# A change to a kernel

A Trainium2 kernel in raw Bass. Each change is traced through the code before it is run; then its result is given, and at the end why.

## The inputs

From the reference program:

~~~python
D_MODEL = 1024
BATCH = 1
SEQ = 512
DEPTH = 1
DEC_BATCH = 1
DEC_SEQ = 64
PAST_LEN = 1024
CHUNK = 64
N_META = 16
POOL_W = D_MODEL // 2
POOL_WINDOWS = (2, 4, 8, 16)
N_POOL_GROUPS = len(POOL_WINDOWS)
POOL_GC = POOL_W // N_POOL_GROUPS
POOL_STATE = max(POOL_WINDOWS) - 1
SB_HEADS = 8
SB_HEAD_DIM = 64
ATTN_W = SB_HEADS * SB_HEAD_DIM
QBLOCK = 128
D_FF = 4 * D_MODEL
IN_W = POOL_W + 3 * ATTN_W + 2 * D_MODEL
LN_EPS = 1e-5
ALPHA = (2.0 * DEPTH) ** 0.25
BETA_INIT = (8.0 * DEPTH) ** -0.25
SB_SCALE = SB_HEAD_DIM ** -0.5
kernel_name = "hybrid_pool_stickbreak_streaming_step"
_drawn_inputs = setup_inputs
def setup_inputs(seed: int = 0) -> dict:
    key = jax.random.key(seed)
    ks = jax.random.split(key, 24)
    def nrm(k, shape, scale):
        return jax.random.normal(k, shape, jnp.float32) * scale
    return {
        "x_prompt": nrm(ks[0], (BATCH, SEQ, D_MODEL), 1.0),
        "x_sample": nrm(ks[1], (DEC_BATCH, DEC_SEQ, D_MODEL), 1.0),
        "cache_k": nrm(ks[2], (DEPTH, DEC_BATCH, PAST_LEN, SB_HEADS, SB_HEAD_DIM), 1.0),
        "cache_v": nrm(ks[3], (DEPTH, DEC_BATCH, PAST_LEN, SB_HEADS, SB_HEAD_DIM), 1.0),
        "state_pool": nrm(ks[4], (DEPTH, DEC_BATCH, POOL_STATE, POOL_W), 1.0),
        "meta": nrm(ks[5], (N_META, D_MODEL), 1.0),
        "ln_in_g": 1.0 + nrm(ks[6], (D_MODEL,), 0.05),
        "ln_in_b": nrm(ks[7], (D_MODEL,), 0.02),
        "w_in": nrm(ks[8], (DEPTH, D_MODEL, IN_W), D_MODEL ** -0.5),
        "b_in": nrm(ks[9], (DEPTH, IN_W), 0.02),
        "w_pool_grp": nrm(ks[10], (DEPTH, N_POOL_GROUPS, POOL_GC, POOL_GC), POOL_GC ** -0.5),
        "pool_scale": 1.0 + nrm(ks[11], (DEPTH, POOL_W), 0.1),
        "w_br_pool": nrm(ks[12], (DEPTH, POOL_W, D_MODEL), POOL_W ** -0.5 * BETA_INIT),
        "w_br_attn": nrm(ks[13], (DEPTH, ATTN_W, D_MODEL), ATTN_W ** -0.5 * BETA_INIT),
        "w_out": nrm(ks[14], (DEPTH, D_MODEL, D_MODEL), D_MODEL ** -0.5 * BETA_INIT),
        "b_out": nrm(ks[15], (DEPTH, D_MODEL), 0.02),
        "ln1_g": 1.0 + nrm(ks[16], (DEPTH, D_MODEL), 0.05),
        "ln1_b": nrm(ks[17], (DEPTH, D_MODEL), 0.02),
        "w_mlp1": nrm(ks[18], (DEPTH, D_MODEL, D_FF), D_MODEL ** -0.5 * BETA_INIT),
        "b_mlp1": nrm(ks[19], (DEPTH, D_FF), 0.02),
        "w_mlp2": nrm(ks[20], (DEPTH, D_FF, D_MODEL), D_FF ** -0.5 * BETA_INIT),
        "b_mlp2": nrm(ks[21], (DEPTH, D_MODEL), 0.02),
        "ln2_g": 1.0 + nrm(ks[22], (DEPTH, D_MODEL), 0.05),
        "ln2_b": nrm(ks[23], (DEPTH, D_MODEL), 0.02),
    }
def setup_inputs(seed=0):
    import zlib
    import numpy as np
    out = dict(_drawn_inputs(seed))
    spreads = {}
    factors = {'cache_k': 8.0,
     'cache_v': 3.957,
     'state_pool': 4.142,
     'ln_in_b': 2.737,
     'pool_scale': 3.919,
     'b_out': 3.435,
     'ln1_b': 2.84,
     'b_mlp1': 6.828,
     'b_mlp2': 3.356,
     'ln2_b': 2.912}
    for name, (base, spread) in spreads.items():
        noise = np.random.default_rng([zlib.crc32(name.encode()), seed]).standard_normal(out[name].shape)
        drawn = base * np.exp(spread * noise) if base else spread * noise
        out[name] = __import__('jax').numpy.asarray(drawn.astype(out[name].dtype))
    for name, factor in factors.items():
        out[name] = (out[name] * factor).astype(out[name].dtype)
    return out
~~~

## The kernel

This version passes the check below. Parts that the changes do not touch are left out, as marked.

~~~python
from contextlib import ExitStack
import concourse.bass as bass
from concourse import mybir
F32 = mybir.dt.float32
F32R = mybir.dt.float32r
BF16 = mybir.dt.bfloat16
ALU = mybir.AluOpType
ACT = mybir.ActivationFunctionType
P = 128
D_MODEL, META, SEQ, DEC, PAST = 1024, 16, 512, 64, 1024
HEADS, HD = 8, 64
ATTN_W, POOL_W, D_FF = HEADS * HD, 512, 4096
POOL_WINDOWS = (2, 4, 8, 16)
STATE = max(POOL_WINDOWS) - 1
T = META + SEQ + DEC
TA = SEQ + DEC
HT, HA = T // 2, TA // 2
KC = D_MODEL // P
PAIRS = HEADS // 2
ALPHA = 2.0 ** 0.25
SB_SCALE = HD ** -0.5
LN_EPS = 1e-5
NEG = -1.0e30
# ... lines 24 to 30 stand in the diff
N_K, N_Q, N_U, N_GATE, N_BR, N_OUT = 0, 4, 8, 12, 28, 36
N_MLP1, N_MLP2 = (44, 68), (60, 84)
FH = D_FF // P // 2
V_BIN, V_PSCALE, V_BOUT = 0, 32, 36
V_LNIN_G, V_LNIN_B, V_LN1_G, V_LN1_B, V_LN2_G, V_LN2_B = 44, 52, 60, 68, 76, 84
V_B1, V_B2, V_COUNT = 92, 124, 132
C_U, C_Q, C_K, C_GATE = 0, 4, 8, 16
QS = [max(0, P * b - META) for b in range(5)]
QW = [SEQ - q for q in QS]
OFF = [sum(QW[:b]) for b in range(5)]
ZP = sum(QW)
ZS = 3 * BANK
# ... lines 43 to 48 stand in the diff
    at = 0
    while at < n:
        w = min(n - at, BANK - (dst + at) % BANK)
        yield dst + at, at, w
        at += w
def encoder_step(nc, x, wstream, vecs_d, bv_d, kc_d, vc_d, state_d, wpool_d, y_out, k_out, v_out, s_out):
    with ExitStack() as ctx:
# ... lines 56 to 58 left out
        def sem(name):
            return ctx.enter_context(nc.semaphore(name))
        raw = sb("raw", [RAW, UNIT], F32, 0)
        whi = sb("whi", [SPLIT, UNIT], F32R, 4096)
        wlo = sb("wlo", [SPLIT, UNIT], F32R, 6144)
        h_hi = sb("h_hi", [KC, T], F32R, 8192)
        h_lo = sb("h_lo", [KC, T], F32R, 12928)
        bv = sb("bv", [ATTN_W], F32, 17664)
# ... lines 67 to 81 left out
        gates = sb("gates", [2, KC, TA], F32, A0)
        k_t = sb("k_t", [PAIRS, T], F32, A0 + 9216)
        q_t = sb("q_t", [HEADS, TA], F32, A0 + 11584)
        v_t = sb("v_t", [5, ATTN_W], F32, A0 + 16192)
        attn_hi = sb("attn_hi", [PAIRS, TA], F32R, A0 + 18752)
        attn_lo = sb("attn_lo", [PAIRS, TA], F32R, A0 + 21056)
        u_t = sb("u_t", [4, UT], F32, A0 + 23360)
# ... lines 89 to 94 left out
        pool_hi = sb("pool_hi", [4, TA], F32R, A0 + 9216)
        pool_lo = sb("pool_lo", [4, TA], F32R, A0 + 11520)
        mix_hi = sb("mix_hi", [KC, TA], F32R, A0 + 13824)
        mix_lo = sb("mix_lo", [KC, TA], F32R, A0 + 23360)
        br_a = sb("br_a", [2, HA], F32, A0 + 29000)
        br_b = sb("br_b", [2, HA], F32, A0 + 29576)
# ... lines 101 to 105 left out
        xo = ctx.enter_context(nc.psum_tensor("xo", [P, 2, BANK], F32))
        lin = ctx.enter_context(nc.psum_tensor("lin", [P, 2, BANK], F32))
        small = ctx.enter_context(nc.psum_tensor("small", [P, BANK], F32))
        zf = z[:, :, :].rearrange("p b n -> p (b n)")
        vecs_in, bv_in, wpool_in = sem("vecs_in"), sem("bv_in"), sem("wpool_in")
        kc_in, vc_in, state_in = sem("kc_in"), sem("vc_in"), sem("state_in")
        x_in = [sem(f"x_in{k}") for k in range(KC)]
        unit_in = [sem(f"unit_in{s}") for s in range(RAW)]
        hi_split, lo_split = sem("hi_split"), sem("lo_split")
        half_done, unit_done = sem("half_done"), sem("unit_done")
        bank_free = [sem("bank_free0"), sem("bank_free1")]
        made, consts = sem("made"), sem("consts")
        q_zero, bq8_done = sem("q_zero"), sem("bq8_done")
        v_ready, k_stored, v_stored, s_stored, y_stored = (
            sem("v_ready"), sem("k_stored"), sem("v_stored"), sem("s_stored"), sem("y_stored"))
        qk_done, abs_done, expn_done, ln_done, sp_done = (
            sem("qk_done"), sem("abs_done"), sem("expn_done"), sem("ln_done"), sem("sp_done"))
        sphi_done, splo_done, later_done, tri_done, w_done, pv_done = (
            sem("sphi_done"), sem("splo_done"), sem("later_done"), sem("tri_done"), sem("w_done"), sem("pv_done"))
        attn_hi_done, attn_lo_done = sem("attn_hi_done"), sem("attn_lo_done")
        win_done, ust_done, pooled = sem("win_done"), sem("ust_done"), sem("pooled")
        pool_mm, pool_scaled, pool_hi_done, pool_lo_done = (
            sem("pool_mm"), sem("pool_scaled"), sem("pool_hi_done"), sem("pool_lo_done"))
        sig_done, br_gated, br_summed, mix_hi_done, mix_lo_done = (
            sem("sig_done"), sem("br_gated"), sem("br_summed"), sem("mix_hi_done"), sem("mix_lo_done"))
# ... lines 131 to 133 left out
        class Norm:
            def __init__(self, name, width, r_at, tmp_at, g, b, col):
# ... lines 136 to 141 left out
                self.s = {s: sem(f"{name}_{s}") for s in (
                    "row", "part", "shift_mm", "shift", "d", "sq", "sum", "sumsq", "sums_mm", "step",
                    "var", "std", "rstd", "centred", "scaled", "hi", "affine", "lo", "mm")}
        ln_in = Norm("ln_in", T, 18752, 23488, V_LNIN_G, V_LNIN_B, 0)
        ln1 = Norm("ln1", TA, 0, 4608, V_LN1_G, V_LN1_B, META)
        ln2 = Norm("ln2", TA, 0, 23040, V_LN2_G, V_LN2_B, META)
# ... lines 148 to 153 stand in the diff
        def _(sp):
            def load_unit(q4, j, first=False):
                if not first:
                    sp.wait_ge(lo_split, (q4 - 1) * RAW + j + 1)
                sp.dma_start(raw[:, j, :], wstream[q4 * RAW + j]).then_inc(unit_in[j], 16)
            for k in range(KC):
# ... lines 160 to 162 left out
            sp.dma_start(bv[:, :], bv_d).then_inc(bv_in, 16)
# ... lines 164 to 172 left out
            for k in range(KC):
                sp.wait_ge(ln2.s["hi"], k + 1)
                sp.dma_start(y_out[:, k, :], ln2.r[:, k, :]).then_inc(y_stored, 16)
            sp.wait_ge(y_stored, 16 * KC)
            sp.wait_ge(k_stored, 16)
# ... lines 178 to 180 left out
        def _(pe):
            def split_ready(q4, j):
                pe.wait_ge(lo_split, 4 * q4 + j + 1)
            def product(out, j, k, hi, lo, first, last):
                w_h, w_l = whi[:, j % SPLIT, bass.ts(k, P)], wlo[:, j % SPLIT, bass.ts(k, P)]
                pe.matmul(out, w_h, hi, start=first, stop=False)
                pe.matmul(out, w_h, lo, start=False, stop=False)
                return pe.matmul(out, w_l, hi, start=False, stop=last)
            def linear(q4, j, n, hi, lo, col, hw, chunk0=0, chunk_ready=None, part=(True, True)):
                split_ready(q4, j)
                opens, closes = part
                def free(h):
                    if opens and not (isinstance(n, int) and n == 0):
                        pe.wait_ge(bank_free[h], n)
                def mm(h, k):
                    c = slice(col + h * hw, col + (h + 1) * hw)
                    return product(lin[:, h, 0:hw], j, k, hi[:, chunk0 + k, c], lo[:, chunk0 + k, c],
                                   opens and k == 0, closes and k == KC - 1)
                if chunk_ready is None:
                    for h in range(2):
                        free(h)
                        for k in range(KC):
                            last = mm(h, k)
                        if h == 0 and closes:
                            last.then_inc(half_done, 1)
                    last.then_inc(unit_done, 1)
                else:
                    free(0)
                    free(1)
                    for k in range(KC):
                        chunk_ready(k)
                        for h in range(2):
                            last = mm(h, k)
                            if h == 0 and k == KC - 1 and closes:
                                last.then_inc(half_done, 1)
                    last.then_inc(unit_done, 1)
# ... lines 217 to 223 left out
            def norm_sums(ln):
                pe.wait_ge(ln.s["sum"], KC)
                sum_halves(xo, ln.sum[:, 0, :], ln)
                pe.wait_ge(ln.s["sumsq"], KC)
# ... lines 228 to 232 left out
            for k in range(KC):
                pe.wait_ge(ln_in.s["d"], k + 1)
                for h in range(2):
                    last = pe.matmul(xo[:, h, 0:HT], neg1[:, :], ln_in.d[:, k % 2, h * HT:(h + 1) * HT],
                                     start=(k == 0), stop=(k == KC - 1))
                last.then_inc(ln_in.s["mm"], 1)
            pe.wait_ge(ln_in.s["sumsq"], KC)
            sum_halves(z, ln_in.sumsq[:, 0, :], ln_in).then_inc(ln_in.s["sums_mm"], 1)
# ... lines 241 to 265 stand in the diff
                    pe.wait_ge(made, 8)
                    pe.wait_ge(consts, 1)
                else:
                    pe.wait_ge(w_done, 2 * i)
                if i < 3:
                    for pos, b in enumerate(SAMPLE_BLOCKS[i]):
                        for p in range(PAIRS):
                            keys = k_t[:, p, TAIL:T] if b == 8 else kcache[:, p, bass.ts(b, P)]
                            last = pe.matmul(z[:, pos, bass.ts(p, P)], keys, q_t[:, 2 * p:2 * p + 2, SEQ:TA],
# ... lines 275 to 294 left out
            def subtract(dst, stationary, src, n):
# ... lines 296 to 300 left out
            def suffix_sums(i):
                pe.wait_ge(splo_done, 2 * i + 2)
                if i < 3:
                    if i:
                        pe.wait_ge(later_done, (2, 5)[i - 1])
                    for pos in range(3):
                        last = subtract(pos * BANK, tri_r, pos * BANK, BANK)
                        for before in range(pos):
                            last = subtract(pos * BANK, neg1_r, before * BANK, BANK)
                        if i:
                            last = pe.matmul(z[:, pos, :], neg1[:, :], later[:, i - 1, :],
                                             start=False, stop=True, skip_group_check=True)
                else:
                    for b in range(5):
                        last = subtract(OFF[b], tri_r, OFF[b], QW[b])
                        for c in range(b + 1, 5):
                            last = subtract(OFF[b] + QS[c] - QS[b], neg1_r, OFF[c], QW[c])
                last.then_inc(tri_done, 1)
            def weighted_values(i):
# ... lines 320 to 331 left out
                else:
                    h = i - 3
                    if h >= 2:
                        pe.wait_ge(attn_lo_done, 2 + h - 1)
# ... lines 336 to 342 left out
            def pool_group(s):
                pe.wait_ge(pooled, 1)
                pe.wait_ge(wpool_in, 16)
                pe.wait_ge(attn_lo_done, 2)
                if s:
                    pe.wait_ge(pool_scaled, s)
                if s < 4:
                    pe.matmul(small[:, :], wpool[:, s, :], u_t[:, s, META:UP], start=True, stop=True)\
                        .then_inc(pool_mm, 1)
                else:
                    for g in range(4):
# ... lines 354 to 394 stand in the diff
                if m == 1:
                    pe.wait_ge(ln1.s["row"], 1)
                    norm_shift(ln1)
            norm_sums(ln1)
            for s in range(2):
                if s == 0:
                    linear(U_MLP1[0] // 4, 0, N_MLP1[0], h_hi, h_lo, META, HA,
                           chunk_ready=lambda k: pe.wait_ge(ln1.s["lo"], k + 1))
# ... lines 403 to 423 left out
        def _(act):
            def apart():
                act.wait_ge(consts, 1)
            def split(q4, j):
                act.wait_ge(unit_in[j], 16 * (q4 + 1))
                if not (isinstance(q4, int) and 4 * q4 + j < SPLIT):
                    act.wait_ge(unit_done, 4 * q4 + j - 1)
                nc.scalar.activation(whi[:, j % SPLIT, :], raw[:, j, :], ACT.Copy).then_inc(hi_split, 1)
            def split_next(q4, j):
                split(q4 + (j + 1) // 4, (j + 1) % 4)
# ... lines 434 to 446 left out
            def affine(ln, k):
                act.wait_ge(ln.s["scaled"], k + 1)
                out = ln.r[:, k, :] if ln is ln2 else h_hi[:, k, ln.col:T]
                nc.scalar.activation(out, ln.r[:, k, :], ACT.Identity, bias=vec(ln.b + k),
                                     scale=vec(ln.g + k)).then_inc(ln.s["hi"], 1)
# ... lines 452 to 455 left out
            nc.scalar.activation(neg1_r[:, :], neg1[:, :], ACT.Copy).then_inc(consts, 1)
            for k in range(KC):
                square_chunk(ln_in, k, k % 2)
            split(0, 0)
            root(ln_in)
            act.wait_ge(vecs_in, 16)
            for k in range(KC):
                affine(ln_in, k)
            for m in range(4):
                split_next(0, m)
# ... lines 466 to 477 stand in the diff
                    last = nc.scalar.activation(q_t[rows, 2 * m + e, 0:HA], lin[rows, 0, 0:HA], ACT.Identity,
                                                bias=bq8[rows, m:m + 1], scale=SB_SCALE)
                last.then_inc(bank_free[0], 1)
            use_tables(EXP_AND_LN)
            def softplus_tail(i):
                act.wait_ge(qk_done, i + 1)
                n = (ZS if i < 3 else ZP) // 2
                pieces = [slice(c * n, (c + 1) * n) for c in range(2)]
# ... lines 486 to 495 left out
            def softplus_hi(i):
                n = (ZS if i < 3 else ZP) // 2
                for c in range(2):
                    act.wait_ge(sp_done, 2 * i + c + 1)
                    nc.scalar.activation(sp_hi[:, c * n:(c + 1) * n], sa[:, c * n:(c + 1) * n], ACT.Copy)\
                        .then_inc(sphi_done, 1)
            def weights(i):
                act.wait_ge(tri_done, i + 1)
                n = ZS if i < 3 else ZP
                for a, b in ((0, BANK), (BANK, n)):
                    nc.scalar.activation(sa[:, a:b], zf[:, a:b], ACT.Exp).then_inc(w_done, 1)
            def head_out_hi(i):
                if i < 2:
                    return
                act.wait_ge(pv_done, i + 1)
                if i == 2:
                    for e in range(2):
                        rows = slice(64 * e, 64 * e + 64)
                        src = small[rows, :].rearrange("p (c n) -> p c n", c=PAIRS)[:, :, 64 * e:64 * e + 64]
                        nc.scalar.activation(attn_hi[rows, :, SEQ:TA], src, ACT.Copy).then_inc(attn_hi_done, 1)
                else:
                    h = i - 3
# ... lines 518 to 525 stand in the diff
                                         bias=vec(V_BIN + C_U + m)).then_inc(bank_free[0], 1)
                else:
                    m = u - U_GATE
# ... lines 529 to 568 stand in the diff
                nc.scalar.activation(ln1.r[:, m, 0:HA], lin[:, 0, 0:HA], ACT.Identity,
                                     bias=vec(V_BOUT + m)).then_inc(bank_free[0], 1)
                act.wait_ge(unit_done, U_OUT + m + 1)
                nc.scalar.activation(ln1.r[:, m, HA:TA], lin[:, 1, 0:HA], ACT.Identity,
                                     bias=vec(V_BOUT + m)).then_inc(bank_free[1], 1)
# ... lines 574 to 580 left out
            def hidden(s, it):
                nc.scalar.activation(b1_now[:, :], vecs[:, bass.ds(V_B1 + FH * s + 4 * it, 4)], ACT.Copy)\
                    .then_inc(b1_loaded, 1)
                for j in range(4):
# ... lines 585 to 588 left out
                    for h in range(2):
                        if h == 0:
                            if not (s == 0 and isinstance(c, int) and c == 0):
                                act.wait_ge(f_lo_done, 2 * (FH * s + c))
                            act.wait_ge(half_done, N_MLP1[s] + c + 1)
                        else:
                            act.wait_ge(unit_done, U_MLP1[s] + c + 1)
                        nc.scalar.activation(relu_t[:, h, :], lin[:, h, 0:HA], ACT.Relu,
                                             bias=b1_now[:, j:j + 1]).then_inc(bank_free[h], 1)
                        act.wait_ge(bank_free[h], N_MLP1[s] + c + 1)
# ... lines 599 to 640 left out
        def _(dve):
            tt = nc.vector.tensor_tensor
            def split(q4, j):
                dve.wait_ge(hi_split, 4 * q4 + j + 1)
                tt(wlo[:, j % SPLIT, :], raw[:, j, :], whi[:, j % SPLIT, :].bitcast(F32), ALU.subtract)\
                    .then_inc(lo_split, 1)
            def split_next(q4, j):
                split(q4 + (j + 1) // 4, (j + 1) % 4)
# ... lines 649 to 662 left out
            def normalise(ln):
                s, n = ln.s, ln.w
                dve.wait_ge(s["sums_mm"], 1)
                ts = nc.vector.tensor_scalar
# ... lines 667 to 682 left out
                dve.wait_ge(s["centred"], KC)
                for k in range(KC):
                    tt(ln.r[:, k, :], ln.r[:, k, :], ln.rstd[:, 0, :], ALU.mult).then_inc(s["scaled"], 1)
# ... lines 686 to 689 left out
            def norm_lo(ln, k):
                dve.wait_ge(ln.s["affine"], k + 1)
                dve.wait_ge(ln.s["hi"], k + 1)
                tt(h_lo[:, k, ln.col:T], ln.d[:, k % 2, :], h_hi[:, k, ln.col:T].bitcast(F32), ALU.subtract)\
                    .then_inc(ln.s["lo"], 1)
# ... lines 695 to 713 left out
            nc.vector.tensor_scalar(bq8[:, :], vecs[:, V_BIN + C_Q:V_BIN + C_Q + 4], SB_SCALE, None, ALU.mult)\
                .then_inc(bq8_done, 1)
            def add_bias(out, src, col, freed=None):
                op = nc.vector.tensor_scalar(out, src, vec(col), None, ALU.add)
                if freed is not None:
                    op.then_inc(freed, 1)
            for m in range(4):
# ... lines 721 to 736 stand in the diff
                    last = nc.vector.tensor_scalar(q_t[rows, 2 * m + e, HA:TA], lin[rows, 1, 0:HA],
                                                   vecs[rows, V_BIN + C_Q + m:V_BIN + C_Q + m + 1], SB_SCALE,
                                                   ALU.add, ALU.mult)
                last.then_inc(bank_free[1], 1)
            def softplus(i):
                n = (ZS if i < 3 else ZP) // 2
                for c in range(2):
                    cols = slice(c * n, (c + 1) * n)
                    dve.wait_ge(ln_done, 2 * i + c + 1)
                    nc.vector.scalar_tensor_tensor(out=sa[:, cols], in0=zf[:, cols], scalar=0.0, in1=sa[:, cols],
                                                   op0=ALU.max, op1=ALU.add).then_inc(sp_done, 1)
            def add_later(i):
# ... lines 749 to 755 left out
                tt(acc, terms[0], terms[1], ALU.add).then_inc(later_done, 1)
                for t in terms[2:]:
                    done += 1
                    dve.wait_ge(later_done, done)
                    tt(acc, acc, t, ALU.add).then_inc(later_done, 1)
            def softplus_lo(i):
                n = (ZS if i < 3 else ZP) // 2
                for c in range(2):
                    cols = slice(c * n, (c + 1) * n)
                    dve.wait_ge(sphi_done, 2 * i + c + 1)
                    tt(sp_lo[:, cols], sa[:, cols], sp_hi[:, cols].bitcast(F32), ALU.subtract)\
                        .then_inc(splo_done, 1)
            def head_out_lo(i):
                if i == 2:
                    for e in range(2):
                        rows = slice(64 * e, 64 * e + 64)
                        dve.wait_ge(attn_hi_done, e + 1)
                        src = small[rows, :].rearrange("p (c n) -> p c n", c=PAIRS)[:, :, 64 * e:64 * e + 64]
                        tt(attn_lo[rows, :, SEQ:TA], src, attn_hi[rows, :, SEQ:TA].bitcast(F32), ALU.subtract)\
                            .then_inc(attn_lo_done, 1)
                elif i > 2:
                    h = i - 3
                    rows = slice(64 * (h % 2), 64 * (h % 2) + 64)
# ... lines 779 to 785 stand in the diff
                    add_bias(u_t[:, m, HT:UP], lin[:, 1, 0:UP - HT], V_BIN + C_U + m)
                    add_bias(u_t[:, m, UP + STATE:UT], lin[:, 1, UP - HT:HT], V_BIN + C_U + m, bank_free[1])
# ... lines 788 to 793 stand in the diff
                    nc.vector.tensor_scalar(u_t[:, s, META:UP], small[:, :], vec(V_PSCALE + s), None, ALU.mult)\
                        .then_inc(pool_scaled, 1)
                else:
                    for g in range(4):
# ... lines 798 to 845 stand in the diff
                    stt(out=ln.r[:, bass.ds(m, 1), :], in0=part[:, bass.ds(m, 1), META:T].bitcast(F32),
                        scalar=ALPHA, in1=ln.r[:, bass.ds(m, 1), :], op0=ALU.mult, op1=ALU.add).then_inc(done, 1)
                    dve.wait_ge(done, m + 1)
            for m in range(8):
                split_next(U_OUT // 4 + m // 4, m % 4)
                dve.wait_ge(bank_free[0], N_OUT + m + 1)
                dve.wait_ge(bank_free[1], N_OUT + m + 1)
# ... lines 853 to 860 left out
            def hidden(s, it):
                for j in range(4):
                    c = 4 * it + j
                    split_next(U_MLP1[s] // 4 + it, j)
                    for h in range(2):
                        dve.wait_ge(bank_free[h], N_MLP1[s] + c + 1)
                        tt(relu_sq[:, h, :], relu_t[:, h, :], relu_t[:, h, :], ALU.mult).then_inc(f_sq_done, 1)
                        dve.wait_ge(f_sq_done, 2 * (FH * s + c) + h + 1)
                        dve.wait_ge(f_hi_done, 2 * (FH * s + c) + h + 1)
                        cols = slice(h * HA, (h + 1) * HA)
                        tt(f_lo[:, bass.ds(c, 1), cols], relu_sq[:, h:h + 1, :],
                           f_hi[:, bass.ds(c, 1), cols].bitcast(F32), ALU.subtract).then_inc(f_lo_done, 1)
            for s in range(2):
# ... lines 874 to 877 left out
                if s == 0:
                    with dve.Fori(0, 4) as it:
                        for j in range(4):
                            m = 2 * it + j // 2
                            split_next(U_MLP2[0] // 4 + it, j)
                            if j % 2:
                                dve.wait_ge(bank_free[0], N_MLP2[0] + m + 1)
                                dve.wait_ge(bank_free[1], N_MLP2[0] + m + 1)
# ... lines 886 to 892 left out
                else:
                    dve.wait_ge(ln2.s["part"], 2 * KC)
                    U4 = U_MLP2[1] // 4
                    def pair(it, first=False, final=False):
                        for j in range(4):
# ... lines 898 to 900 left out
                            if j % 2:
                                for h in range(2):
# ... lines 903 to 906 left out
                                    cols = slice(h * HA, (h + 1) * HA)
# ... lines 908 to 929 left out
        def _(pool):
# ... lines 931 to 980 left out
            for g, w in enumerate(POOL_WINDOWS):
                src, reach = u_t[:, g, :], 1
                while reach < w:
# ... lines 984 to 988 left out
                    src, reach = dst, 2 * reach
# ... lines 990 to 995 left out
                last = nc.gpsimd.tensor_tensor(u_t[:, g, META:UT], src[:, META:UT], u_t[:, g, META:UT],
# ... lines 997 to 1003 left out
            def add_chunk(ln, k, par):
                first = isinstance(k, int) and k == 0
                for t, acc, src in (("d", ln.sum, ln.d), ("sq", ln.sumsq, ln.sq)):
                    done = ln.s["sum"] if t == "d" else ln.s["sumsq"]
                    pool.wait_ge(ln.s[t], k + 1)
                    if first:
                        nc.gpsimd.tensor_copy(acc[:, 0, :], src[:, par, :]).then_inc(done, 1)
# ... lines 1011 to 1019 left out
def kernel(**inputs):
# ... lines 1021 to 1023 left out
    def units(w):
        n = w.shape[1] // P
        return w.reshape(w.shape[0] // P, P, n, P).transpose(2, 1, 0, 3).reshape(n, P, -1)
    a = {n: np.asarray(v) for n, v in inputs.items()}
    w_in = a["w_in"][0]
    w_u, w_q, w_k, w_v = (w_in[:, i * 512:(i + 1) * 512] for i in range(4))
# ... lines 1030 to 1036 stand in the diff
    cols = [a["b_in"][0], a["pool_scale"][0], a["b_out"][0], a["ln_in_g"], a["ln_in_b"], a["ln1_g"][0],
            a["ln1_b"][0], a["ln2_g"][0], a["ln2_b"][0], a["b_mlp1"][0], a["b_mlp2"][0]]
    arrays = {
        "x_t": np.concatenate([a["meta"], a["x_prompt"][0], a["x_sample"][0]]).T.reshape(KC, P, T),
        "w_stream": stream,
        "vecs": np.concatenate([c.reshape(-1, P) for c in cols]).T,
        "b_v": np.broadcast_to(a["b_in"][0][1536:2048], (P, ATTN_W)),
        "k_cache": a["cache_k"].reshape(PAST, PAIRS, P).transpose(2, 1, 0),
        "v_cache": a["cache_v"].reshape(PAST // P, P, ATTN_W).transpose(1, 0, 2),
# ... lines 1046 to 1061 left out
~~~

## The check

Each version is built for the chip and then run in the instruction-level simulator with its race detector on. The run must end, and the outputs must be finite and agree with the reference within bounds. A version can fail by a data race, a semaphore race, a deadlock, NaN or inf, wrong values, a read of memory that it has not written, or a refusal by the build. The simulator fills memory that was never written with NaN and refuses most reads of bytes that still belong to an earlier tile.

## Change 1, to the kernel above

~~~diff
--- before.py
+++ after.py
@@ -24,7 +24,7 @@
 BANK = 512
 EXP_AND_LN, SIGMOIDS = 6, 2
 UNIT = KC * P
-U_K, U_V, U_Q, U_U, U_GATE, U_BR, U_OUT = 0, 4, 8, 12, 16, 32, 40
+U_K, U_Q, U_V, U_U, U_GATE, U_BR, U_OUT = 0, 4, 8, 12, 16, 32, 40
 U_MLP1, U_MLP2 = (48, 80), (64, 96)
 UNITS = 112
 RAW, SPLIT = 4, 2
@@ -43,6 +43,10 @@
 TAIL = T - P
 SAMPLE_BLOCKS = [(8, 7, 6), (5, 4, 3), (2, 1, 0)]
 ITEMS = 3 + HEADS
+_halves = [(u, h) for u in range(U_U, U_BR) for h in range(2)]
+BEFORE = [_halves[4 * i - 2:4 * i + 1] for i in range(1, ITEMS - 1)]
+BEFORE = [[]] + BEFORE + [_halves[-2:]]
+AFTER = [_halves[:2]] + [_halves[4 * i + 1:4 * i + 2] for i in range(1, ITEMS - 1)] + [[]]
 UP = META + SEQ
 UT = UP + STATE + DEC
 def bank_pieces(dst, n):
@@ -148,6 +152,8 @@
         block = ctx.enter_context(nc.Block())
         def vec(col):
             return vecs[:, bass.ds(col, 1)]
+        def v_bank(t):
+            return xo[:, t, :] if t < 2 else lin[:, t - 2, :] if t < 4 else small[:, :]
         def both(t, w):
             return t.rearrange("p (b n) -> p b n", b=2)
         @block.sync
@@ -241,25 +247,38 @@
             for m in range(4):
                 linear(0, m, N_K + m, h_hi, h_lo, 0, HT,
                        chunk_ready=(lambda k: pe.wait_ge(ln_in.s["lo"], k + 1)) if m == 0 else None)
-            for j in range(4):
-                split_ready(1, j)
-                for c in range(2):
-                    k = 2 * j + c
-                    m_h = whi[:, j % SPLIT, bass.ts(c, ATTN_W)]
-                    m_l = wlo[:, j % SPLIT, bass.ts(c, ATTN_W)]
-                    for t in range(5):
-                        t0 = min(t * P, TAIL)
-                        out = z[:, t, :] if t < 3 else xo[:, t - 3, :]
-                        hi, lo = h_hi[:, k, t0:t0 + P], h_lo[:, k, t0:t0 + P]
-                        pe.matmul(out, hi, m_h, start=(k == 0), stop=False)
-                        pe.matmul(out, hi, m_l, start=False, stop=False)
-                        last = pe.matmul(out, lo, m_h, start=False, stop=(k == KC - 1))
-                last.then_inc(unit_done, 1)
             for m in range(4):
-                linear(2, m, N_Q + m, h_hi, h_lo, META, HA)
+                linear(1, m, N_Q + m, h_hi, h_lo, META, HA)
+            def values():
+                for j in range(4):
+                    split_ready(2, j)
+                    for c in range(2):
+                        k = 2 * j + c
+                        m_h = whi[:, j % SPLIT, bass.ts(c, ATTN_W)]
+                        m_l = wlo[:, j % SPLIT, bass.ts(c, ATTN_W)]
+                        for t in range(5):
+                            t0 = min(t * P, TAIL)
+                            hi, lo = h_hi[:, k, t0:t0 + P], h_lo[:, k, t0:t0 + P]
+                            pe.matmul(v_bank(t), hi, m_h, start=(k == 0), stop=False)
+                            pe.matmul(v_bank(t), hi, m_l, start=False, stop=False)
+                            last = pe.matmul(v_bank(t), lo, m_h, start=False, stop=(k == KC - 1))
+                    last.then_inc(unit_done, 1)
+            def linear_half(u, h):
+                if u < U_GATE:
+                    n, col, hw = N_U + u - U_U, 0, HT
+                else:
+                    n, col, hw = N_GATE + u - U_GATE, META, HA
+                if h == 0:
+                    split_ready(u // 4, u % 4)
+                if u == U_U:
+                    pe.wait_ge(v_ready, 5)
+                pe.wait_ge(bank_free[h], n)
+                c = slice(col + h * hw, col + (h + 1) * hw)
+                for k in range(KC):
+                    last = product(lin[:, h, 0:hw], u, k, h_hi[:, k, c], h_lo[:, k, c], k == 0, k == KC - 1)
+                last.then_inc(half_done if h == 0 else unit_done, 1)
             def scores(i):
                 if i == 0:
-                    pe.wait_ge(v_ready, 5)
                     pe.wait_ge(bank_free[0], N_Q + 4)
                     pe.wait_ge(bank_free[1], N_Q + 4)
                     pe.wait_ge(kc_in, 16)
@@ -354,41 +373,47 @@
                         last = pe.matmul(small[:, bass.ts(g, DEC)], wpool[:, g, :], u_t[:, g, UP + STATE:UT],
                                          start=(g == 0), stop=True, skip_group_check=True)
                     last.then_inc(pool_mm, 1)
+            def branch_pool(m, h):
+                if h == 0:
+                    split_ready(U_BR // 4 + m // 4, m % 4)
+                pe.wait_ge(bank_free[h], N_BR + m)
+                for k in range(4):
+                    product(lin[:, h, 0:HA], m, k, pool_hi[:, k, h * HA:(h + 1) * HA],
+                            pool_lo[:, k, h * HA:(h + 1) * HA], k == 0, k == 3)
+            def branch_attn(m, h):
+                for k in range(4):
+                    if m == 0 and h == 0 and k == 3:
+                        pe.wait_ge(attn_lo_done, 2 + HEADS)
+                    last = product(xo[:, h, 0:HA], m, 4 + k, attn_hi[:, k, h * HA:(h + 1) * HA],
+                                   attn_lo[:, k, h * HA:(h + 1) * HA], k == 0, k == 3)
+                last.then_inc(half_done if h == 0 else unit_done, 1)
             for i in range(ITEMS):
-                units = [U_U + 2 * i, U_U + 2 * i + 1] if i < 2 else []
-                if i >= 3:
-                    units = [U_GATE + 2 * (i - 3), U_GATE + 2 * (i - 3) + 1]
                 scores(i)
-                for step in range(2):
-                    if units:
-                        u = units[step]
-                        if u < U_GATE:
-                            linear(u // 4, u % 4, N_U + u - U_U, h_hi, h_lo, 0, HT)
-                        else:
-                            linear(u // 4, u % 4, N_GATE + u - U_GATE, h_hi, h_lo, META, HA)
-                    if step == 0:
-                        suffix_sums(i)
+                if i == 0:
+                    values()
+                for u, h in BEFORE[i]:
+                    linear_half(u, h)
+                if i == ITEMS - 2:
+                    pool_group(3)
+                suffix_sums(i)
+                for u, h in AFTER[i]:
+                    linear_half(u, h)
+                if i == ITEMS - 1:
+                    pe.wait_ge(pool_lo_done, 2)
+                    branch_pool(0, 0)
+                    branch_pool(0, 1)
                 weighted_values(i)
-                if i - 3 >= 3:
-                    pool_group(i - 6)
-            def branches(q4, j, n):
-                split_ready(q4, j)
+                if ITEMS - 5 <= i <= ITEMS - 3:
+                    pool_group(i - (ITEMS - 5))
+                if i == ITEMS - 2:
+                    pool_group(4)
+            pe.wait_ge(attn_lo_done, 2 + HEADS - 1)
+            branch_attn(0, 0)
+            branch_attn(0, 1)
+            for m in range(1, 8):
                 for h in range(2):
-                    pe.wait_ge(bank_free[h], n)
-                    c = slice(h * HA, (h + 1) * HA)
-                    for k in range(4):
-                        product(lin[:, h, 0:HA], j, k, pool_hi[:, k, c], pool_lo[:, k, c], k == 0, k == 3)
-                    for k in range(4):
-                        last = product(xo[:, h, 0:HA], j, 4 + k, attn_hi[:, k, c], attn_lo[:, k, c],
-                                       k == 0, k == 3)
-                    if h == 0:
-                        last.then_inc(half_done, 1)
-                last.then_inc(unit_done, 1)
-            pe.wait_ge(pool_lo_done, 2)
-            pe.wait_ge(attn_lo_done, 2 + HEADS)
-            with pe.Fori(0, 2) as it:
-                for j in range(4):
-                    branches(U_BR // 4 + it, j, N_BR + 4 * it + j)
+                    branch_pool(m, h)
+                    branch_attn(m, h)
             for m in range(8):
                 linear(U_OUT // 4 + m // 4, m % 4, N_OUT + m, mix_hi, mix_lo, 0, HA,
                        chunk_ready=(lambda k: pe.wait_ge(mix_lo_done, 2 * k + 2)) if m == 0 else None)
@@ -466,12 +491,10 @@
                 act.wait_ge(half_done, N_K + m + 1)
                 nc.scalar.activation(k_t[:, m, 0:HT], lin[:, 0, 0:HT], ACT.Identity,
                                      bias=vec(V_BIN + C_K + m)).then_inc(bank_free[0], 1)
-            for j in range(4):
-                split_next(1, j)
             act.wait_ge(bq8_done, 1)
             act.wait_ge(q_zero, 1)
             for m in range(4):
-                split_next(2, m)
+                split_next(1, m)
                 act.wait_ge(half_done, N_Q + m + 1)
                 for e in range(2):
                     rows = slice(64 * e, 64 * e + 64)
@@ -518,8 +541,10 @@
                     rows = slice(64 * (h % 2), 64 * (h % 2) + 64)
                     nc.scalar.activation(attn_hi[rows, h // 2, 0:SEQ], xo[rows, h % 2, :], ACT.Copy)\
                         .then_inc(attn_hi_done, 1)
-            def unit_between(u):
-                if u < U_GATE:
+            def after_half(u, h):
+                if h:
+                    split((u + 2) // 4, (u + 2) % 4)
+                elif u < U_GATE:
                     m = u - U_U
                     act.wait_ge(half_done, N_U + m + 1)
                     nc.scalar.activation(u_t[:, m, 0:HT], lin[:, 0, 0:HT], ACT.Identity,
@@ -529,40 +554,42 @@
                     act.wait_ge(half_done, N_GATE + m + 1)
                     nc.scalar.activation(gates[:, m // KC, m % KC, 0:HA], lin[:, 0, 0:HA], ACT.Identity,
                                          bias=vec(V_BIN + C_GATE + m)).then_inc(bank_free[0], 1)
+            split(2, 1)
             for i in range(ITEMS):
-                units = [U_U + 2 * i, U_U + 2 * i + 1] if i < 2 else []
-                if i >= 3:
-                    units = [U_GATE + 2 * (i - 3), U_GATE + 2 * (i - 3) + 1]
                 softplus_tail(i)
-                if units:
-                    split_next(units[0] // 4, units[0] % 4)
+                if i == 0:
+                    split(2, 2)
+                for u, h in BEFORE[i][:1]:
+                    after_half(u, h)
                 softplus_hi(i)
-                if units:
-                    unit_between(units[0])
-                    split_next(units[1] // 4, units[1] % 4)
+                for u, h in BEFORE[i][1:]:
+                    after_half(u, h)
+                if i == 0:
+                    split(2, 3)
+                    split(3, 0)
+                    split(3, 1)
+                if i == ITEMS - 1:
+                    act.wait_ge(pool_scaled, 5)
+                    act.wait_ge(k_stored, 16)
+                    nc.scalar.activation(pool_hi[:, :, 0:SEQ], u_t[:, :, META:UP], ACT.Copy)\
+                        .then_inc(pool_hi_done, 1)
+                    nc.scalar.activation(pool_hi[:, :, SEQ:TA], u_t[:, :, UP + STATE:UT], ACT.Copy)\
+                        .then_inc(pool_hi_done, 1)
                 weights(i)
-                if units:
-                    unit_between(units[1])
+                for u, h in AFTER[i]:
+                    after_half(u, h)
                 head_out_hi(i)
-            act.wait_ge(pool_scaled, 5)
-            act.wait_ge(k_stored, 16)
-            nc.scalar.activation(pool_hi[:, :, 0:SEQ], u_t[:, :, META:UP], ACT.Copy).then_inc(pool_hi_done, 1)
-            nc.scalar.activation(pool_hi[:, :, SEQ:TA], u_t[:, :, UP + STATE:UT], ACT.Copy)\
-                .then_inc(pool_hi_done, 1)
             act.wait_ge(v_stored, 32)
             use_tables(SIGMOIDS)
-            with act.Fori(0, 2) as it:
-                for j in range(4):
-                    m = 4 * it + j
-                    split_next(U_BR // 4 + it, j)
-                    for g in range(2):
-                        nc.scalar.activation(gates[:, g, bass.ds(m, 1), :], gates[:, g, bass.ds(m, 1), :],
-                                             ACT.Sigmoid).then_inc(sig_done, 1)
-                    for h in range(2):
-                        act.wait_ge(br_summed, 2 * m + h + 1)
-                        apart()
-                        nc.scalar.activation(mix_hi[:, bass.ds(m, 1), h * HA:(h + 1) * HA], br_a[:, h:h + 1, :],
-                                             ACT.Copy).then_inc(mix_hi_done, 1)
+            for m in range(8):
+                for g in range(2):
+                    nc.scalar.activation(gates[:, g, m, :], gates[:, g, m, :], ACT.Sigmoid).then_inc(sig_done, 1)
+                if m:
+                    split_next(U_BR // 4 + m // 4, m % 4)
+                for h in range(2):
+                    act.wait_ge(br_summed, 2 * m + h + 1)
+                    nc.scalar.activation(mix_hi[:, m, h * HA:(h + 1) * HA], br_a[:, h, :], ACT.Copy)\
+                        .then_inc(mix_hi_done, 1)
             for m in range(8):
                 split_next(U_OUT // 4 + m // 4, m % 4)
                 act.wait_ge(half_done, N_OUT + m + 1)
@@ -721,16 +748,9 @@
                 split_next(0, m)
                 dve.wait_ge(unit_done, U_K + m + 1)
                 add_bias(k_t[:, m, HT:T], lin[:, 1, 0:HT], V_BIN + C_K + m, bank_free[1])
-            for j in range(4):
-                split_next(1, j)
-            dve.wait_ge(unit_done, U_V + 4)
-            dve.wait_ge(bv_in, 16)
-            for t in range(5):
-                tt(v_t[:, t, :], z[:, t, :] if t < 3 else xo[:, t - 3, :], bv[:, :], ALU.add)\
-                    .then_inc(v_ready, 1)
             dve.wait_ge(q_zero, 1)
             for m in range(4):
-                split_next(2, m)
+                split_next(1, m)
                 dve.wait_ge(unit_done, U_Q + m + 1)
                 for e in range(2):
                     rows = slice(64 * e, 64 * e + 64)
@@ -779,7 +799,9 @@
                     dve.wait_ge(attn_hi_done, 2 + h + 1)
                     tt(attn_lo[rows, h // 2, 0:SEQ], xo[rows, h % 2, :], attn_hi[rows, h // 2, 0:SEQ].bitcast(F32),
                        ALU.subtract).then_inc(attn_lo_done, 1)
-            def unit_between(u):
+            def after_half(u, h):
+                if h == 0:
+                    return
                 dve.wait_ge(unit_done, u + 1)
                 if u < U_GATE:
                     m = u - U_U
@@ -788,6 +810,7 @@
                 else:
                     m = u - U_GATE
                     add_bias(gates[:, m // KC, m % KC, HA:TA], lin[:, 1, 0:HA], V_BIN + C_GATE + m, bank_free[1])
+                split((u + 2) // 4, (u + 2) % 4)
             def pool_scale(s):
                 dve.wait_ge(pool_mm, s + 1)
                 if s < 4:
@@ -798,48 +821,58 @@
                         last = nc.vector.tensor_scalar(u_t[:, g, UP + STATE:UT], small[:, bass.ts(g, DEC)],
                                                        vec(V_PSCALE + g), None, ALU.mult)
                     last.then_inc(pool_scaled, 1)
+            def values_out():
+                dve.wait_ge(unit_done, U_V + 4)
+                dve.wait_ge(bv_in, 16)
+                for t in range(5):
+                    tt(v_t[:, t, :], v_bank(t), bv[:, :], ALU.add).then_inc(v_ready, 1)
+            def pool_lo_part(piece, cols, src):
+                dve.wait_ge(pool_hi_done, piece + 1)
+                tt(pool_lo[:, :, cols], src, pool_hi[:, :, cols].bitcast(F32), ALU.subtract)\
+                    .then_inc(pool_lo_done, 1)
+            split(2, 1)
             for i in range(ITEMS):
-                units = [U_U + 2 * i, U_U + 2 * i + 1] if i < 2 else []
-                if i >= 3:
-                    units = [U_GATE + 2 * (i - 3), U_GATE + 2 * (i - 3) + 1]
-                if units:
-                    split_next(units[0] // 4, units[0] % 4)
                 softplus(i)
+                if i == 0:
+                    split(2, 2)
+                softplus_lo(i)
                 add_later(i)
-                softplus_lo(i)
-                if units:
-                    unit_between(units[0])
-                    split_next(units[1] // 4, units[1] % 4)
-                    unit_between(units[1])
+                for u, h in BEFORE[i]:
+                    after_half(u, h)
+                if i == 0:
+                    split(2, 3)
+                    split(3, 0)
+                    values_out()
+                    split(3, 1)
+                if i == ITEMS - 2:
+                    pool_scale(3)
+                if i == ITEMS - 1:
+                    pool_lo_part(0, slice(0, SEQ), u_t[:, :, META:UP])
+                    pool_lo_part(1, slice(SEQ, TA), u_t[:, :, UP + STATE:UT])
+                for u, h in AFTER[i]:
+                    after_half(u, h)
                 head_out_lo(i)
-                if i - 3 >= 3:
-                    pool_scale(i - 6)
-            dve.wait_ge(pool_hi_done, 1)
-            tt(pool_lo[:, :, 0:SEQ], u_t[:, :, META:UP], pool_hi[:, :, 0:SEQ].bitcast(F32), ALU.subtract)\
-                .then_inc(pool_lo_done, 1)
-            dve.wait_ge(pool_hi_done, 2)
-            tt(pool_lo[:, :, SEQ:TA], u_t[:, :, UP + STATE:UT], pool_hi[:, :, SEQ:TA].bitcast(F32), ALU.subtract)\
-                .then_inc(pool_lo_done, 1)
-            with dve.Fori(0, 2) as it:
-                for j in range(4):
-                    m = 4 * it + j
-                    split_next(U_BR // 4 + it, j)
-                    for h in range(2):
-                        cols = slice(h * HA, (h + 1) * HA)
-                        dve.wait_ge(half_done, N_BR + m + 1) if h == 0 else dve.wait_ge(unit_done, U_BR + m + 1)
-                        dve.wait_ge(sig_done, 2 * m + 2)
-                        tt(br_a[:, h:h + 1, :], lin[:, h:h + 1, 0:HA], gates[:, 0, bass.ds(m, 1), cols], ALU.mult)
-                        tt(br_b[:, h:h + 1, :], xo[:, h:h + 1, 0:HA], gates[:, 1, bass.ds(m, 1), cols], ALU.mult)\
-                            .then_inc(bank_free[h], 1)
-                        dve.wait_ge(bank_free[h], N_BR + m + 1)
-                        tt(br_a[:, h:h + 1, :], br_a[:, h:h + 1, :], br_b[:, h:h + 1, :], ALU.add)\
-                            .then_inc(br_summed, 1)
-                    for h in range(2):
-                        cols = slice(h * HA, (h + 1) * HA)
-                        dve.wait_ge(mix_hi_done, 2 * m + h + 1)
-                        tt(mix_lo[:, bass.ds(m, 1), cols], br_a[:, h:h + 1, :],
-                           mix_hi[:, bass.ds(m, 1), cols].bitcast(F32), ALU.subtract).then_inc(mix_lo_done, 1)
-                    dve.wait_ge(mix_lo_done, 2 * m + 2)
+                if ITEMS - 5 <= i <= ITEMS - 3:
+                    pool_scale(i - (ITEMS - 5))
+                if i == ITEMS - 2:
+                    pool_scale(4)
+            for m in range(8):
+                if m:
+                    split_next(U_BR // 4 + m // 4, m % 4)
+                for h in range(2):
+                    cols = slice(h * HA, (h + 1) * HA)
+                    dve.wait_ge(half_done, N_BR + m + 1) if h == 0 else dve.wait_ge(unit_done, U_BR + m + 1)
+                    dve.wait_ge(sig_done, 2 * m + 2)
+                    tt(br_a[:, h, :], lin[:, h, 0:HA], gates[:, 0, m, cols], ALU.mult)
+                    tt(br_b[:, h, :], xo[:, h, 0:HA], gates[:, 1, m, cols], ALU.mult).then_inc(bank_free[h], 1)
+                    dve.wait_ge(bank_free[h], N_BR + m + 1)
+                    tt(br_a[:, h, :], br_a[:, h, :], br_b[:, h, :], ALU.add).then_inc(br_summed, 1)
+                for h in range(2):
+                    cols = slice(h * HA, (h + 1) * HA)
+                    dve.wait_ge(mix_hi_done, 2 * m + h + 1)
+                    tt(mix_lo[:, m, cols], br_a[:, h, :], mix_hi[:, m, cols].bitcast(F32), ALU.subtract)\
+                        .then_inc(mix_lo_done, 1)
+                dve.wait_ge(mix_lo_done, 2 * m + 2)
             stt = nc.vector.scalar_tensor_tensor
             def add_residual(ln, m):
                 for part, done in ((h_hi, ln.s["part"]), (h_lo, ln.s["row"])):
@@ -1030,7 +1063,7 @@
     w2 = a["w_mlp2"][0].reshape(2, 2, KC, P, KC, P).transpose(0, 4, 1, 3, 2, 5).reshape(2, 2 * KC, P, UNIT)
     w1 = units(a["w_mlp1"][0])
     stream = np.concatenate([
-        units(w_k), w_v.reshape(4, 2, P, ATTN_W).transpose(0, 2, 1, 3).reshape(4, P, UNIT), units(w_q), units(w_u),
+        units(w_k), units(w_q), w_v.reshape(4, 2, P, ATTN_W).transpose(0, 2, 1, 3).reshape(4, P, UNIT), units(w_u),
         units(w_in[:, 2048:]),
         np.concatenate([units(a["w_br_pool"][0]), units(a["w_br_attn"][0])], axis=2),
         units(a["w_out"][0]), w1[:FH], w2[0], w1[FH:], w2[1]])
~~~

### Trace

1. The diff in order.
 - Unit indices: `U_K, U_Q, U_V` become 0, 4, 8; the host stream is reordered at the end.
 - `BEFORE`/`AFTER` distribute 40 halves, units 12 to 31, over 11 items.
 - `v_bank`: the value banks become xo 0-1, lin 0-1 and small.
 - PE: Q runs before V; `values()` moves behind `scores(0)`; `linear_half` fills one lin bank; `v_ready` moves from `scores` to unit 12.
 - PE: `branch_pool`/`branch_attn` and the item loop are new; pool groups move to items 6 to 9.
 - ACT: `after_half`, new split positions, `pool_hi` inside item 10, unrolled branch loop without `apart()`.
 - DVE: values moved to `values_out`, `after_half`, and `softplus_lo(i)` now stands before `add_later(i)`; `pool_lo` moves into item 10.

2. Tables. `_halves` has 20*2 = 40 entries. AFTER[0] = 0,1. BEFORE[1] = 2,3,4 = (13,0),(13,1),(14,0); AFTER[1] = 5 = (14,1). BEFORE[9] = 34..36, AFTER[9] = 37, BEFORE[10] = 38,39 = (31,0),(31,1). Each half occurs once, in order. The stream gives K, Q, V, U, which matches the new indices.

3. Split slots. ACT writes unit n over unit n-2 after `unit_done` n-1. K splits 1..4, Q splits 5..8, then `split(2,1)` is 9 (needs 8 units done), 10 needs 9, 11 needs 10, 12 needs 11, 13 needs 12. `after_half(12,1)` splits 14, `(31,1)` splits 33, branch m=1 splits 34 and m=7 splits 40; the output loop starts at 41. No unit is missing or repeated, and DVE issues the same list.

4. Can item 0 deadlock? PE `values()` needs `lo_split` 12, which DVE gives after `softplus_lo(0)`; that needs `sphi_done` 2, which ACT gives after `split(2,2)`, which needs unit 8 done. Unit 8 needs only `lo_split` 9, from the Q loop. ACT `split(3,1)` needs 12 units, which `values()` completes. The chain ends.

5. Do the value banks hold live data? `scores(0)` has already waited for `bank_free` 8 on both lin banks (4 K + 4 Q). z is no longer a value bank, so `scores(0)` needs no `v_ready`. Refilling lin for unit 12 waits `v_ready` 5 and `bank_free` N_U = 8. `weighted_values(0)` comes after that wait on the same PE queue, so v_t and small are ordered too.

6. lin counts: N_BR = 28 = 4+4+4+16 frees per bank, agreeing with `branch_pool(0,h)`. (14,0) needs `bank_free[0]` 10, given by ACT after (13,0), which stands before `softplus_hi(1)`. Nothing circular.

7. The reordered pair on DVE. `softplus(i)` writes `sa`; `softplus_lo(i)` reads `sa` and increments `splo_done`; `add_later(i)` sums terms into `later`. Its term list lies in the left-out lines 749-755. Before the change it stood ahead of `softplus_lo`, when `sp_lo` of the item did not exist, and `later` enters the matmul with the full F32 `neg1`. So the printed lines point to softplus values in `sa` as the terms.
 ACT `weights(i)` overwrites that buffer: `nc.scalar.activation(sa[:, a:b], zf[:, a:b], ACT.Exp)`, behind only `act.wait_ge(tri_done, i + 1)`. Question: does `tri_done` still imply that `add_later(i)` has read?
 Formerly yes: `splo_done` came behind `add_later` on the DVE queue, strict FIFO by the Trainium skill's page on PSUM, and `tri_done` depends on `splo_done`.

8. Item 0 under the new order: PE reaches `suffix_sums(0)` only after `values()`, whose unit 11 waits for `lo_split` 12. DVE issues `split(2,3)` after `add_later(0)`. That orders the reads before `weights(0)`, so item 0 closes.

9. Item 1. DVE: `softplus(1)`, `softplus_lo(1)` (`splo_done` 4), then `add_later(1)` (`later_done` 3, 4, 5), then `after_half` for (13,1). PE before `suffix_sums(1)`:
 - (13,0): `lo_split` 14, given in item 0; `bank_free[0]` 9 from ACT.
 - (13,1): `bank_free[1]` 9, given by DVE in AFTER[0].
 - (14,0): `lo_split` 15, given by `split(3,2)` in AFTER[0]; `bank_free[0]` 10 from ACT.
 - `suffix_sums(1)`: `splo_done` 4, and `later_done` `(2, 5)[0]` = 2, reached by `add_later(0)`.
 None comes from DVE behind `add_later(1)`. ACT on its own: `half_done` for (13,0) and (14,0), both from PE; `split(3,3)` needs `unit_done` 14 and a raw slot released by `lo_split` 12. No DVE event later than `splo_done` 4 stands before `weights(1)`. The write of `sa` and the three reading adds are therefore unordered. The wait for `later_done` 5 belongs to `suffix_sums(2)`, after `weights(1)`.

10. Item 2 onward: `later` has only two consumers on PE, `later[:, 0]` and `later[:, 1]`, and the last threshold is 5, so only `add_later(0)` and `add_later(1)` should add. The exposure is item 1 alone.

11. Remaining places. `pool_hi` shares words with k_t and follows `softplus_tail(10)`, hence `qk_done` 11, and waits `k_stored`. `pool_lo` follows `pool_hi_done`. `pool_scaled` 5 comes from DVE at the end of item 9, fed by `pool_group(4)` after `weighted_values(9)`; no cycle. `branch_attn(0,0)` waits `attn_lo_done` 9 (heads 0 to 6, freeing xo 0) and at k=3 waits 10, before xo 1 is touched. Sigmoid of `gates[1,7]` follows `br_summed` of m=6, and DVE wrote it before the branch loop. All ordered.

12. Weighing. The schedule, counts and banks hold. The one lost order is `add_later(1)` against `weights(1)` on `sa`: no semaphore path on any schedule, whatever the timing. It rests on the terms being `sa`, which the old position and the F32 matmul support. A data race is expected as the first report.

Verdict before the run: it fails with a data race (chance of passing: 17 in 100).

### Result

The version failed with a data race.

~~~text
RaceCondition: Single-core race (core 0)
WRITE(sa_76) without proper synchronization with prior op READ(sa_76) which is DVE instruction #93, but this WRITE is only synchronized with DVE instructions through #92.
Prior Instruction I-5990 : DVE TensorTensor wait:S[sp_done]>=4 out=[dt.float32@later_79_set+512:[[1024, 128], [1, 512]]] in=[dt.float32@later_79_set:[[1024, 128], [1, 512]], dt.float32@sa_76_set:[[1536, 128], [1, 512]]] op=AluOpType.add  update:S[later_done]++1
Current Instruction I-4741 : ACT Activation wait:S[tri_done]>=2 out=[dt.float32@sa_76_set:[[1536, 128], [1, 512]]] in=[dt.float32@z_set:[[1536, 128], [1, 512]], 0, 1, 0] func=ActivationFunctionType.Exp  update:S[w_done]++1
~~~

## Trying a fix

Steps 9 and 12 found this fault: DVE #93 is the first add of `add_later(1)`, reading `sa`; the Exp behind `tri_done` 2 is the first write of `weights(1)`. A `later_done` wait there keeps the early `softplus_lo`; restoring the old order would not.

~~~diff
--- before.py
+++ after.py
@@ -524,4 +524,6 @@
                         .then_inc(sphi_done, 1)
             def weights(i):
+                if i < 2:
+                    act.wait_ge(later_done, (2, 5)[i])
                 act.wait_ge(tri_done, i + 1)
                 n = ZS if i < 3 else ZP
~~~

`later_done` 5 counts the last add of `add_later(1)`, so ACT overwrites `sa` only after all its reads; 2 does so for item 0. No cycle arises: those adds need `sp_done` and `softplus_lo`, whose ACT inputs precede `weights`. The counts 2 and 5 are those of `suffix_sums`. The remaining risk is a second fault in the large reordering, in left-out lines. Chance of passing: 83 in 100.

The patched version passed the check.

The run confirms that the added wait removes the race, and no second fault showed in the simulator; the patched version was not run on a chip. The patch cures the fault. It gives up the overlap of `weights(1)` with the adds of `add_later(1)`. For item 0 the wait is not needed by step 8. That 2 and 5 count the last adds is read from the thresholds of `suffix_sums`, which needs the finished sums; the term lists stand in the left-out lines 749-755. `add_later(i)` before `softplus_lo(i)` would also do, at the cost of that swap.

## Why change 1 failed

A semaphore orders a later write only behind the reads issued before its increment, or waited for before it. The old place of `add_later`, on DVE's strict FIFO queue, gave that cover; the swap took it away. The rule comes from the message and the code. The Trainium skill's architecture page calls unsynchronised access by two engines a real hazard, so a chip could sum weights into `later`; how often was not run.

The trace in hindsight. The trace's forecast was right, and steps 7 to 9 decided it. Step 7 inferred from the printed lines that the left-out term list lies in `sa`; the message shows `sa` as one input of the first add of item 1, the item that steps 9 and 10 expected, and settles that for this add; its other input is `later[:, 0]`, the sum from item 0.

Step 4 is false in "Unit 8 needs only `lo_split` 9": `values()` stands behind `scores(0)` on PE, so unit 8 also waits for `bank_free` 8 on both banks, `made` 8, `consts` 1 and `kc_in` 16. The patched version kept that order and met no deadlock there.

To carry over. When two instructions on one engine swap places, list every later overwrite of what the first one reads, and every later use of what it writes, that was ordered through the second one's semaphore, and check each trip for another event that still covers it.
